# Two-layer transformer mixing latent attention, stick-breaking attention, RWKV and FFN

A Trainium2 kernel in Tile, and a series of changes to it. Each change is traced through the code, then its result is given.

For each layer the kernel projects `x` into query, key, value and RWKV features, runs RWKV in chunks of 64, then interleaves four attention generators, two each of `mla` and `stick`, through the sorted list `seq`. Fp32 operands are split into a rounded part and a remainder, and `mm3` sums three products of them in PSUM. Each attention block computes scores on the tensor engine, weights on the scalar and vector engines (in `stick` on gpsimd too), transposes the weights into `wt4`, multiplies by `V` and stores its rows to `mixd` in DRAM. Tiles take slots of a tag at their first write, tiles of a tag in code order, and semaphores are derived from the tile accesses. The output projection then reads `mixd` back, and the FFN follows it.

## The inputs

The reference program's inputs, by name, type and shape:

~~~text
x: float32 [1, 1024, 1024]
w_in: float32 [2, 1024, 2912]
mla_q_norm: float32 [2, 192]
mla_w_uq: float32 [2, 192, 384]
mla_kv_norm: float32 [2, 128]
mla_w_ukv: float32 [2, 128, 512]
rwkv_mu: float32 [2, 1792]
rwkv_w0: float32 [2, 512]
rwkv_w2: float32 [2, 64, 512]
rwkv_a0: float32 [2, 512]
rwkv_a2: float32 [2, 64, 512]
rwkv_g2: float32 [2, 128, 512]
rwkv_k_k: float32 [2, 512]
rwkv_k_a: float32 [2, 512]
rwkv_r_k: float32 [2, 8, 64]
rwkv_gn_g: float32 [2, 512]
rwkv_gn_b: float32 [2, 512]
w_o: float32 [2, 1024, 1024]
ln1_g: float32 [2, 1024]
ln1_b: float32 [2, 1024]
ffn_w_up: float32 [2, 1024, 5632]
ffn_conv_w: float32 [2, 3, 2816]
ffn_conv_b: float32 [2, 2816]
ffn_w_down: float32 [2, 2816, 1024]
ln2_g: float32 [2, 1024]
ln2_b: float32 [2, 1024]
~~~

## The kernel

This version passes the check below. Parts that the changes do not touch are left out, as marked.

~~~python
import math
from contextlib import ExitStack
import numpy as np
import concourse.bass as bass
import concourse.tile as tile
from concourse import mybir
from concourse.masks import make_identity, make_causal_mask
F32 = mybir.dt.float32
F32R = mybir.dt.float32r
AF = mybir.ActivationFunctionType
ALU = mybir.AluOpType
AX = mybir.AxisListType
PSUM = bass.MemoryType.PSUM
DRAM = bass.MemoryType.DRAM
P = 128
S = 1024
D = 1024
L = 2
KT = D // P
NT = S // P
IN_COLS = 2912
SBQ, SBK, SBV = 0, 256, 512
CQ, CKV, KROPE = 768, 960, 1088
RW = 1120
RWKV_COLS = 1792
DFF = 2816
NF = DFF // P
C = 64
NCH = S // C
HC = NCH // 2
W2 = HC * C
ALPHA = (2 * L) ** 0.25
LN_EPS = 1e-5
RMS_EPS = 1e-6
GN_EPS = 64e-5
EC = math.exp(-0.5)
SPLIT_MLA = (0, 0)
SPLIT_STICK = (0, 4)
MLA_AHEAD = 4
STREAM_ORDER = (-3, 0, 0, 1)
Y_LAG = 2
PRIORITY = {
    "wload": 100,
    "x_transpose": 20,
    "ln_apply": -30,
    "mla_prep": -10,
    "av_store": 10,
    "rw_prep": 20,
    "rw_chain_q": 80,
    "w_transpose": -10,
    "rw_chain_y2": -60,
    "rw_chain_s": 40,
    "mix_load": -10,
}
def prioritized(f):
    off = PRIORITY[f.__name__]
    def g(self, *a, **kw):
        with self.tc.high_priority(offset=off):
            return f(self, *a, **kw)
    return g
class Body:
    def __init__(self, ctx, tc, a):
        self.ctx, self.tc, self.nc, self.a = ctx, tc, tc.nc, a
        self.n = 0
        self.ptags = {}
        self.rot = 0
        self.sq = 0
        self.sn = self.kn = 0
    def nm(self, s):
        self.n += 1
        return f"{s}_{self.n}"
    def pool(self, ctx, name, bufs=1, **kw):
        return ctx.enter_context(self.tc.tile_pool(name=self.nm(name), bufs=bufs, **kw))
    def t(self, pool, shape, tag, dt=F32, bufs=None):
        kw = {} if bufs is None else {"bufs": bufs}
        return pool.tile(shape, dt, tag=tag, name=self.nm(tag), **kw)
    def psum(self, ctx, **tags):
        ps = self.pool(ctx, "psum", space=PSUM)
        for t, (w, b) in tags.items():
            self.ptags[t] = (ps, w, b)
    def pst(self, tag):
        ps, w, b = self.ptags[tag]
        return self.t(ps, [P, w], "ps" + tag, bufs=b)
    def mm_ps(self):
        return self.pst("mm")
    def ps1(self):
        return self.pst("ps")
    def ps2(self):
        self.rot = (self.rot + 1) % 4
        return self.pst(("pa", "py", "pa", "pq")[self.rot])
    def constants(self):
        nc, ctx = self.nc, self.ctx
        self.cp = cp = self.pool(ctx, "const")
        self.dr = self.pool(ctx, "dram", space=DRAM)
        self.ident = self.t(cp, [P, P], "ident")
        make_identity(nc, self.ident)
        self.identr = self.t(cp, [P, P], "identr", F32R)
        nc.vector.tensor_copy(self.identr, self.ident)
        self.negm = self.t(cp, [P, P], "negm", F32R)
        with ExitStack() as c:
# ... lines 101 to 105 left out
        with ExitStack() as c:
# ... lines 107 to 110 left out
            nc.vector.tensor_copy(self.bonesr, b)
            nc.vector.scalar_tensor_tensor(self.cent, b, -1.0 / 64, self.ident, op0=ALU.mult, op1=ALU.add)
        self.ones = self.t(cp, [P, 1], "ones")
        nc.vector.memset(self.ones, 1.0)
        self.onesr = self.t(cp, [P, P], "onesr", F32R)
        nc.vector.tensor_copy(self.onesr, self.ones.to_broadcast([P, P]))
        self.maskA = self.t(cp, [P, P], "maskA")
        nc.vector.memset(self.maskA, 1.0)
        for r in range(2):
# ... lines 120 to 171 left out
    def pp(self, name, i=0):
        c = self.off[name] + i
        return self.pv[:, 0, c : c + 1]
    def split(self, hi, lo, src, eng=None):
        self.nc.scalar.copy(hi, src)
        (eng or self.nc.vector).tensor_tensor(lo, src, hi.bitcast(F32), op=ALU.subtract)
    def mm3(self, out, lh, ll, rh, rl, start, stop):
        mm = self.nc.tensor.matmul
        mm(out, lh, rh, start=start, stop=False)
        mm(out, lh, rl, start=False, stop=False)
        mm(out, ll, rh, start=False, stop=stop)
    @prioritized
    def x_transpose(self, xt, i, tag="ps"):
        nc = self.nc
        for q in range(2):
            pt = self.pst(tag)
            for k in range(4):
                kk = 4 * q + k
                nc.tensor.transpose(pt[:, k * P : k * P + P], xt[:, kk * P : kk * P + P], self.ident)
            src = pt.rearrange("p (k t) -> p k t", t=P)
            sl = (slice(None), slice(4 * q, 4 * q + 4), slice(i * P, i * P + P))
            self.split(self.xTh[sl], self.xTl[sl], src)
    def new_xT(self, pool):
        self.xTh = self.t(pool, [P, KT, S], "xTh", F32R)
        self.xTl = self.t(pool, [P, KT, S], "xTl", F32R)
    def wtile(self, src, k=True, bufs=2):
        raw = self.t(self.wp, [P, S], "raw", bufs=2)
        hi = self.t(self.wp, [P, S], "whi" if k else "wdh", F32R, bufs=bufs)
        lo = self.t(self.wp, [P, S], "wlo" if k else "wdl", F32R, bufs=bufs)
        return raw, hi, lo
    @prioritized
    def wload(self, src, segs, eng=None):
        nc = self.nc
        raw, hi, lo = self.wtile(src)
        v = src.rearrange("(k p) c -> p k c", p=P)
        k3 = lambda t: t.rearrange("p (k c) -> p k c", c=P)
        o = 0
        for c0, n in segs:
            nc.sync.dma_start(k3(raw)[:, :, o : o + n], v[:, :, c0 : c0 + n])
            o += n
        self.split(hi, lo, raw, eng)
        return k3(hi), k3(lo)
    def proj_h(self, hi, lo, h):
        pt = self.mm_ps()
        s = slice(h * 512, h * 512 + 512)
        for k in range(KT):
            self.mm3(pt, hi[:, k, :], lo[:, k, :], self.xTh[:, k, s], self.xTl[:, k, s], k == 0, k == KT - 1)
        return pt
    def proj_copy(self, hi, lo, d):
        for h in range(2):
            self.nc.scalar.copy(d[:, h * 512 : h * 512 + 512], self.proj_h(hi, lo, h))
    def proj_T(self, hi, lo):
        pt = self.mm_ps()
        for h in range(2):
            s = slice(h * 512, h * 512 + 512)
            for k in range(KT):
                self.mm3(pt[:, s], hi[:, k, :], lo[:, k, :], self.xTh[:, k, s], self.xTl[:, k, s], k == 0, k == KT - 1)
        return pt
    def proj_sb(self, l, pool, step):
        nc, W = self.nc, self.a["w_in"][l]
        for j in range(2):
            for base, dst in ((SBQ, self.sqd), (SBK, self.skd)):
                hi, lo = self.wload(W, [(base + j * P, P)], nc.gpsimd)
                d = self.t(pool, [P, S], "pst", bufs=4)
                self.proj_copy(hi, lo, d)
                nc.sync.dma_start(dst[j], d)
                step(4)
        for j in range(2):
            hi, lo = self.wload(W, [(SBV + j * P, P)], nc.gpsimd)
            d = self.t(pool, [P, S], "pst", bufs=4)
            self.proj_copy(hi, lo, d)
            o = self.t(pool, [P, S], "pst", bufs=4)
            for q in range(2):
                pt = self.ps2()
                for i in range(4):
                    ii = 4 * q + i
                    nc.tensor.transpose(pt[:, i * P : i * P + P], d[:, ii * P : ii * P + P], self.ident)
                nc.vector.tensor_copy(o[:, q * 512 : q * 512 + 512], pt)
            step(4)
            nc.sync.dma_start(self.svd[j], o.rearrange("p (i v) -> p i v", v=P))
    def proj_mla(self, l, pool):
        nc, W = self.nc, self.a["w_in"][l]
        mc = []
        for j, segs in enumerate(([(CQ, P)], [(CQ + 128, 64), (KROPE, 64)], [(CKV, P)])):
            hi, lo = self.wload(W, segs)
            d = self.t(pool, [P, S], "pst", bufs=4)
            self.proj_copy(hi, lo, d)
            mc.append(d)
        return mc
    def proj_rw(self, l, j, pool, tag, eng=None):
        nc, W = self.nc, self.a["w_in"][l]
        hi, lo = self.wload(W, [(RW + j * P, P)], eng)
        d = self.t(pool, [P, S], tag, bufs=4 if tag == "pst" else 1)
        mu = self.pp("rwkv_mu", j)
        cl = self.t(self.cp, [P, 1], "shc", bufs=4)
        for h in range(2):
            o = h * 512
            ps = self.proj_h(hi, lo, h)
            nc.scalar.activation(d[:, o : o + 512], ps, AF.Identity, scale=self.om[:, j : j + 1])
            if h:
                nc.vector.tensor_tensor(d[:, o : o + 1], d[:, o : o + 1], cl, op=ALU.add)
            else:
                nc.vector.tensor_scalar(cl, ps[:, 511:512], mu, None, op0=ALU.mult)
            nc.vector.scalar_tensor_tensor(d[:, o + 1 : o + 512], ps[:, :511], mu, d[:, o + 1 : o + 512], op0=ALU.mult, op1=ALU.add)
        return d
    def attn_out(self, wt, nb, V, av):
        for j in range(nb):
            self.nc.tensor.matmul(av, V[:, j, :], wt[:, j, :], start=j == 0, stop=j == nb - 1)
    def pieces(self, LL):
        if LL <= 512:
            return [(0, LL)]
        n = 384 if LL == 640 else 512
        return [(0, n), (n, LL)]
    @prioritized
    def w_transpose(self, wt, w, nb, tag="av"):
        nc = self.nc
        for j0 in range(0, nb, 4):
            n = min(4, nb - j0)
            pt = self.pst(tag)
            for j in range(n):
                nc.tensor.transpose(pt[:, j * P : j * P + P], w[:, (j0 + j) * P : (j0 + j + 1) * P], self.ident)
            nc.scalar.copy(wt[:, j0 : j0 + n, :].rearrange("p a b -> p (a b)"), pt[:, : n * P])
        return wt
    def stick(self, wp, ip, hp):
        for pr in range(2):
            if hp == 0:
                self.sv = self.t(wp, [P, NT, P], "mv")
                self.nc.sync.dma_start(self.sv, self.svd[pr])
            V = self.sv
            qk = self.stick_qk(wp, pr, hp)
            for i in range(NT)[:: 1 - 2 * pr]:
                self.stick_block(i, pr, hp, qk, V, wp, ip)
                yield
    def stick_qk(self, wp, pr, hp):
        nc = self.nc
        rq, rk = (self.t(self.pp_, [P, S], "pst", bufs=4) for _ in range(2))
        hr = slice(hp * 64, hp * 64 + 64)
        for h in range(2):
            nc.sync.dma_start(rq[h * 64 : h * 64 + 64], self.sqd[pr][hr])
            nc.sync.dma_start(rk[h * 64 : h * 64 + 64], self.skd[pr][hr])
        q2, k2, kl = (self.t(wp, [P, S], f"{n}{hp}", F32R, bufs=1) for n in ("qh", "kh", "kl"))
        nc.scalar.copy(q2, rq)
        nc.scalar.copy(k2, rk)
        self.lo4(q2, rq, q2, slice(64, 128), SPLIT_STICK[pr])
        self.lo4(kl, rk, k2, slice(0, 128), SPLIT_STICK[pr])
        return q2, k2, kl
    def lo4(self, lo, src, hi, r, n):
        eng = self.nc.gpsimd if n else self.nc.vector
        w = S // max(n, 1)
        for o in range(0, S, w):
            s = slice(o, o + w)
            eng.tensor_tensor(lo[r, s], src[r, s], hi[r, s].bitcast(F32), op=ALU.subtract)
    def stick_block(self, i, pr, hp, qk, V, wp, ip):
        nc = self.nc
        mm = nc.tensor.matmul
        q2, k2, kl = qk
        nb, LL = i + 1, (i + 1) * P
        qs = slice(i * P, i * P + P)
        be = self.t(wp, [P, S], "mexp", bufs=3)
        n = self.sn = self.sn + 1
        self.kn += 1
        kp = self.kp3[self.kn % 3]
        for u, (a0, a1) in enumerate(self.pieces(LL)):
            self.sq = 1 - self.sq
            s = self.pst(("py", "pq")[self.sq])[:, : a1 - a0]
            mm(s, q2[:, qs], k2[:, a0:a1], start=True, stop=False)
            mm(s, q2[:, qs], kl[:, a0:a1], start=False, stop=True)
            nc.scalar.activation(be[:, a0:a1], s, AF.Tanh, scale=0.0625)
        self.stick_post(be, kp, i, LL, nb, n, V, hp, pr, wp)
    def stick_post(self, be, kp, i, LL, nb, n, V, hp, pr, wp):
        nc = self.nc
        dg = be[:, i * P : LL]
        nc.gpsimd.affine_select(out=dg, in_=dg, pattern=[[-1, P]], base=0, channel_multiplier=1, compare_op=ALU.is_gt, fill=-1.0)
        nc.vector.tensor_scalar(kp[:, : LL - 1], be[:, 1:LL], -0.5, 0.5, op0=ALU.mult, op1=ALU.add)
        kv = kp[:, : LL - 1][:, ::-1]
        nc.vector.tensor_tensor_scan(kv, kv, self.ones.to_broadcast([P, LL - 1]), 1.0, op0=ALU.mult, op1=ALU.mult)
        nc.vector.scalar_tensor_tensor(be[:, :LL], be[:, :LL], 1.0, kp[:, :LL], op0=ALU.add, op1=ALU.mult)
        wt = self.w_transpose(self.wt4[:, n % 6], be, nb, "pa")
        self.av_store(wt, nb, V, hp, self.mixd[pr], i, wp, "pa", 0.5)
    @prioritized
    def av_store(self, wt, nb, V, hp, dst, i, wp, tag, sc=1.0):
        nc = self.nc
        hr = slice(hp * 64, hp * 64 + 64)
        av = self.pst(tag)[:, :P]
        self.attn_out(wt, nb, V, av)
        ot = self.t(wp, [P, P], "avo", bufs=2)
        nc.scalar.mul(ot[hr], av[hr], sc)
        nc.sync.dma_start(dst[hr, i * P : i * P + P], ot[hr])
    def exact2(self, ps, st, src, tp, rows=slice(0, P)):
        hi, lo = (self.t(tp, [P, W2], n, F32R) for n in ("sh", "sl"))
        self.split(hi[rows], lo[rows], src)
        return lambda start, stop: (
            self.nc.tensor.matmul(ps, st, hi[rows], start=start, stop=False),
            self.nc.tensor.matmul(ps, st, lo[rows], start=False, stop=stop),
        )
    @prioritized
    def mla_prep(self, l, mc, kp, wp):
        nc, a = self.nc, self.a
        ip = self.ip
        wr = self.t(kp, [P, 1280], "wr")
# ... lines 372 to 389 left out
        A = self.t(ip, [P, 6, S], "Aa", F32R)
        mh, ml = [A[:, j] for j in range(3)], [A[:, 3 + j] for j in range(3)]
        def rms(js, n, gcol):
# ... lines 393 to 398 left out
            for s in halves:
                ps = self.ps2()
                for j, (q, rows) in enumerate(sqs):
                    self.exact2(ps, self.onesr[:rows, :], q[:rows, s], wp, slice(0, rows))(j == 0, j == len(sqs) - 1)
                nc.scalar.activation(r[:, s], ps, AF.Ln, scale=1.0 / n, bias=self.rmse)
            nc.scalar.activation(r, r, AF.Exp, scale=-0.5)
            for i, (j, rows) in enumerate(js):
                t = mc[j]
                nc.vector.scalar_tensor_tensor(t[:rows], t[:rows], self.pp(gcol, i)[:rows], r[:rows], op0=ALU.mult, op1=ALU.mult)
# ... lines 408 to 440 left out
        for i in range(0, NT, 2):
            V = self.t(wp, [P, 2, 256], "mvs")
# ... lines 443 to 456 left out
    def mla(self, wp, hp):
        nc = self.nc
        r96 = slice(0, 96)
        for pr in range(2):
            if hp == 0:
                self.mv = self.t(wp, [P, NT, P], "mv")
                nc.sync.dma_start(self.mv, self.mvd[pr])
            V = self.mv
            rq, rk = (self.t(self.pp_, [P, S], "pst", bufs=4) for _ in range(2))
            nc.sync.dma_start(rq[r96], self.mqd[2 * pr + hp])
            nc.sync.dma_start(rk[r96], self.mkd[2 * pr + hp])
            qh, ql, kh, kl = (self.t(wp, [P, S], f"{n}{hp}", F32R, bufs=1) for n in ("qh", "ql", "kh", "kl"))
            eng = nc.gpsimd if pr else None
            for h, lo, r in ((kh, kl, rk), (qh, ql, rq)):
                nc.scalar.copy(h[r96], r[r96])
                self.lo4(lo, r, h, r96, SPLIT_MLA[pr])
            for i in range(NT)[:: 1 - 2 * pr]:
                self.mla_block(i, pr, hp, (qh[r96], ql[r96], kh[r96], kl[r96]), V, wp)
                yield
    def mla_block(self, i, pr, hp, qk, V, wp):
        nc = self.nc
        sc = 96 ** -0.5
        qh, ql, kh, kl = qk
        nb, LL = i + 1, (i + 1) * P
        qs = slice(i * P, i * P + P)
        st = self.t(wp, [P, 12], "mst", bufs=4)
        e = self.t(wp, [P, S], "mexp", bufs=3)
        pcs = self.pieces(LL)
        n = len(pcs)
        for u, (a0, a1) in enumerate(pcs):
            sp = self.pst("sc")
            s = sp[:, : a1 - a0]
            last = u == n - 1
            self.mm3(s, qh[:, qs], ql[:, qs], kh[:, a0:a1], kl[:, a0:a1], True, not last)
            if last:
                nc.tensor.matmul(sp[:, a1 - a0 - P : a1 - a0], self.identr, self.negm, start=False, stop=True)
            c = lambda o, u=u: st[:, o + u : o + u + 1]
            nc.vector.reduce_max(c(0), s, axis=AX.X)
            if u:
                nc.vector.tensor_scalar(c(2), c(0), -sc, st[:, 2:3], op0=ALU.mult, op1=ALU.min)
            else:
                nc.vector.tensor_scalar(c(2), c(0), -sc, None, op0=ALU.mult)
            nc.scalar.activation(e[:, a0:a1], s, AF.Exp, scale=sc, bias=c(2), accum_out=c(4))
        self.mla_post(st, e, pcs, n, nb, sc, pr, hp, i, V, wp)
    def mla_post(self, st, e, pcs, n, nb, sc, pr, hp, i, V, wp):
        nc = self.nc
        if n == 1:
            nc.vector.reciprocal(st[:, 6:7], st[:, 4:5])
        else:
            nc.scalar.activation(st[:, 7:8], st[:, 0:1], AF.Exp, scale=sc, bias=st[:, 3:4])
            nc.vector.scalar_tensor_tensor(st[:, 5:6], st[:, 4:5], st[:, 7:8], st[:, 5:6], op0=ALU.mult, op1=ALU.add)
            nc.vector.reciprocal(st[:, 6:7], st[:, 5:6])
        for u, (a0, a1) in enumerate(pcs):
            if u < n - 1:
                nc.vector.tensor_scalar(e[:, a0:a1], e[:, a0:a1], st[:, 7:8], st[:, 6:7], op0=ALU.mult, op1=ALU.mult)
            else:
                nc.vector.tensor_scalar(e[:, a0:a1], e[:, a0:a1], st[:, 6:7], None, op0=ALU.mult)
        self.sn += 1
        wt = self.w_transpose(self.wt4[:, self.sn % 6], e, nb)
        self.av_store(wt, nb, V, hp, self.mixd[2 + pr], i, wp, "av")
    def q2(self, tp):
        return self.t(tp, [P, W2], "q2", bufs=self.q2n)
    def q4(self, tp):
        return self.t(tp, [P, S], "q4", bufs=self.q4n)
    def bsum(self, ps, src, tp):
        hi, lo = (self.t(tp, [P, W2], "q2", F32R, bufs=self.q2n) for _ in range(2))
        self.split(hi, lo, src)
        self.nc.tensor.matmul(ps, self.bonesr, hi, start=True, stop=False)
        self.nc.tensor.matmul(ps, self.bonesr, lo, start=False, stop=True)
    @prioritized
    def rw_prep(self, ft, k, w2a2, tp):
        nc = self.nc
        fc = slice(ft * P, ft * P + P)
        om = self.om
        tw, ta = self.t(self.tpa, [P, S], "tw"), self.t(self.tpa, [P, S], "ta")
        kk = self.t(self.tpa, [P, S], "kk")
        halves = (slice(0, 512), slice(512, 1024))
        for rows, dst, o in ((slice(0, 64), tw, 22), (slice(64, 128), ta, 26)):
            for s in halves:
                ps = self.ps2()
                self.mm3(ps, w2a2[0][rows, fc], w2a2[1][rows, fc], self.lora[0][rows, s], self.lora[1][rows, s], True, True)
                nc.scalar.activation(dst[:, s], ps, AF.Tanh, scale=0.5, bias=om[:, o + ft : o + ft + 1])
        nc.scalar.activation(kk, k, AF.Square, scale=self.pp("rwkv_k_k", ft))
        for s in halves:
            ps = self.ps2()
# ... lines 542 to 544 left out
        nc.scalar.activation(kk, kk, AF.Exp, scale=-0.5)
        nc.vector.scalar_tensor_tensor(kk, k, self.pp("rwkv_k_k", ft), kk, op0=ALU.mult, op1=ALU.mult)
        return tw, ta, kk
    def rw_stage1(self, ft, hf, rkv, prep, Aa, tp):
        nc = self.nc
        tk = slice(hf * W2, hf * W2 + W2)
        pr_, pk, pvv = (t[:, tk] for t in rkv)
        L_, av, kk = (t[:, tk] for t in prep)
        ps1 = self.ps2
        Vz = self.Vz[0]
        Vt = Vz.rearrange("p (j x) -> p j x", x=2 * P)[:, :, C : C + P]
        c3 = lambda t: t.rearrange("p (c i) -> p c i", i=C)
        pv4 = lambda t: t.rearrange("p (j e i) -> p j e i", e=2, i=C)
        G, iG = self.q2(tp), self.q2(tp)
        nc.vector.tensor_scalar(L_, L_, 1.0, None, op0=ALU.add)
        nc.vector.tensor_tensor_scan(L_, self.m01, L_, 0.0, op0=ALU.mult, op1=ALU.add)
        nc.scalar.activation(G, L_, AF.Exp, scale=-0.5 * EC)
        nc.scalar.activation(iG, L_, AF.Exp, scale=0.5 * EC)
        nc.gpsimd.tensor_copy(self.Gc[:, hf * HC : hf * HC + HC, ft], c3(G)[:, :, C - 1])
        AR = self.q4(tp).rearrange("p (a j e i) -> p a j e i", a=2, e=2, i=C)
        BK = self.q4(tp).rearrange("p (j e x i) -> p j e x i", e=2, x=2, i=C)
        kk4, G4, iG4 = pv4(kk), pv4(G), pv4(iG)
        for e in range(2):
            s_ = 1 - e
            nc.vector.scalar_tensor_tensor(AR[:, 0, :, s_, 1:C], kk4[:, :, e, 1:C], -1.0, G4[:, :, e, 0 : C - 1], op0=ALU.mult, op1=ALU.mult)
            nc.vector.tensor_scalar(AR[:, 0, :, s_, 0:1], kk4[:, :, e, 0:1], -1.0, None, op0=ALU.mult)
            nc.gpsimd.tensor_tensor(AR[:, 1, :, s_, :], pv4(pr_)[:, :, e, :], G4[:, :, e, :], op=ALU.mult)
        nc.sync.dma_start(self.ard[4 * hf : 4 * hf + 4, :, ft].rearrange("j p t -> p j t"), AR[:, 1].rearrange("p j e i -> p j (e i)"))
        nc.vector.scalar_tensor_tensor(kk, av, 1.0, kk, op0=ALU.add, op1=ALU.mult)
        for e in range(2):
            nc.vector.scalar_tensor_tensor(BK[:, :, 1 - e, 1 - e, :], kk4[:, :, e, :], 0.5, iG4[:, :, e, :], op0=ALU.mult, op1=ALU.mult)
        nc.scalar.activation(av, av, AF.Identity, scale=self.om[:, 18 + ft : 19 + ft], bias=self.om[:, 14 + ft : 15 + ft])
        nc.vector.tensor_tensor(av, av, pk, op=ALU.mult)
        for e in range(2):
            nc.vector.tensor_tensor(BK[:, :, 1 - e, e, :], pv4(av)[:, :, e, :], iG4[:, :, e, :], op=ALU.mult)
        nc.vector.scalar_tensor_tensor(av, pr_, self.pp("rwkv_r_k", ft), av, op0=ALU.mult, op1=ALU.mult)
        ps = ps1()
        self.bsum(ps, av, tp)
        bv = self.q2(tp)
        nc.vector.tensor_tensor(bv, ps, pvv, op=ALU.mult)
        nc.sync.dma_start(self.bvd[4 * hf : 4 * hf + 4, :, ft].rearrange("j p t -> p j t"), bv.rearrange("p (j t) -> p j t", t=P))
        flat = lambda t: t.rearrange("p a i -> p (a i)")
        for g in range(2):
            js = slice(2 * g, 2 * g + 2)
            RB = self.t(tp, [P, 2, 4, P], "RB", bufs=2)
            X = self.t(tp, [P, 2, 2, P], "X", bufs=2)
            pt = ps1()
            for q in range(2):
                j = 2 * g + q
                nc.tensor.transpose(pt[:, q * P : q * P + P], flat(AR[:, 0, j]), self.ident)
                nc.tensor.matmul(pt[:, (2 + q) * P : (3 + q) * P], pvv[:, j * P : j * P + P], self.cent, start=True, stop=True)
            pa = pt[:, 0:256].rearrange("p (q h k) -> p h q k", q=2, h=2)
            for h in range(2):
                nc.scalar.copy(X[:, h, :, h * C : h * C + C], pa[:, h])
            nc.scalar.copy(Vt[:, js, :], pt[:, 256:512].rearrange("p (q v) -> p q v", q=2))
            pb = ps1()
            for cc in range(4):
                nc.tensor.transpose(pb[:, cc * P : cc * P + P], flat(BK[:, 2 * g + cc // 2, cc % 2]), self.ident)
            pbv = pb.rearrange("p (c h k) -> p h c k", c=4, h=2)
            nc.scalar.copy(RB[:, :, :, C:P], pbv)
            for h in range(2):
                hr = slice(h * C, h * C + C)
                pA = ps1()
                for cc in range(4):
                    nc.tensor.matmul(pA[:, cc * P : cc * P + P], flat(BK[hr, 2 * g + cc // 2, cc % 2]), AR[hr, :, 2 * g + cc // 2, cc % 2, :], start=True, stop=True)
                pAv = pA.rearrange("p (c x) -> p c x", x=P)
                mk = self.maskA
                nc.vector.tensor_tensor(Aa[:, h, HC * hf + 4 * g : HC * hf + 4 * g + 4, :], pAv[:, :, 0:C], mk[:, None, 0:C].to_broadcast([P, 4, C]), op=ALU.mult)
                nc.vector.tensor_tensor(RB[:, h, :, 0:C], pAv[:, :, C:P], mk[:, None, C:P].to_broadcast([P, 4, C]), op=ALU.mult)
            pkv = ps1()[:, :256].rearrange("p (h q v) -> p h q v", h=2, q=2)
            for h in range(2):
                for q in range(2):
                    j = 2 * g + q
                    for e in range(2):
                        kr = slice(64 - 64 * e, 128 - 64 * e)
                        orow = slice(64 * e, 64 * e + 64)
                        nc.tensor.matmul(pkv[orow, h, q, :], Aa[kr, h, HC * hf + 2 * j + e, :], Vt[kr, j, h * C : h * C + C], start=True, stop=True)
            for h in range(2):
                nc.scalar.copy(X[:, h, :, C - h * C : P - h * C], pkv[:, h])
            gj = slice(4 * hf + 2 * g, 4 * hf + 2 * g + 2)
            RBv = RB.rearrange("p h (j e) x -> p h j (e x)", e=2)
            for h in range(2):
                nc.sync.dma_start(self.rbd[gj, :, 2 * ft + h].rearrange("j p x -> p j x"), RBv[:, h])
                nc.sync.dma_start(self.xxd[gj, :, 2 * ft + h].rearrange("j p x -> p j x"), X[:, h])
        for e in range(2):
            kr = slice(64 - 64 * e, 128 - 64 * e)
            for h in range(2):
                nc.sync.dma_start(self.psd[4 * hf : 4 * hf + 4, kr, 2 * ft + h, e, :].rearrange("j p x -> p j x"), Vz.rearrange("p (j h x) -> p j h x", h=2, x=P)[kr, :, h, :])
    def rw_inv(self, st, tp, Aa):
        nc = self.nc
        v32 = lambda t: t.rearrange("p (a b) -> p a b", b=32)
        LA = v32(self.t(tp, [P, S], "LA"))
        T = v32(self.t(tp, [P, S], "T"))
        pd = self.t(tp, [P, S], "pd")
        M = self.t(tp, [P, 16, 16], "M")
        nc.gpsimd.memset(T, 0.0)
        Tf = T.rearrange("p a b -> p (a b)")
        nc.gpsimd.memset(Tf[:, 0:1024:33], 1.0)
        Af = Aa.rearrange("p h (j e) x -> p (h j) e x", e=2)
        for q in range(4):
            r = slice(32 * q, 32 * q + 32)
            x0 = 32 * (q % 2)
            nc.vector.transpose(LA[r], Af[r, :, q // 2, x0 : x0 + 32].rearrange("p f t -> p t f"))
            if q % 2:
                yield
        blk = lambda ap, off, dims: bass.AP(tensor=ap.tensor, offset=ap.offset + off, ap=[list(ap.ap[0])] + [list(d) for d in dims])
        mul = lambda o, x, y: nc.vector.tensor_tensor(o, x, y, op=ALU.mult)
        red = lambda o, x: nc.vector.tensor_reduce(o, x, axis=AX.X, op=ALU.add)
        for t in range(1, 16):
            pr = pd[:, : 2 * t * t].rearrange("p (b j i) -> p b j i", b=2, j=t)
            mul(pr, blk(LA, t * 32, [[528, 2], [0, t], [1, t]]), blk(T, 0, [[528, 2], [1, t], [32, t]]))
            red(blk(T, t * 32, [[528, 2], [1, t]]), pr)
            if t % 3 == 0:
                yield
        for j0 in range(0, 16, 4):
            ni = 16 - j0
            pr = pd[:, : 16 * 4 * ni].rearrange("p (t j i) -> p t j i", t=16, j=4)
            mul(pr, blk(LA, 512 + j0, [[32, 16], [0, 4], [1, ni]]), blk(T, j0 * 32 + j0, [[0, 16], [1, 4], [32, ni]]))
            red(M[:, :, j0 : j0 + 4], pr)
            yield
        for t0 in range(0, 16, 4):
            ni = t0 + 4
            pr = pd[:, : 4 * 16 * ni].rearrange("p (t j i) -> p t j i", t=4, j=16)
            mul(pr, blk(T, (16 + t0) * 32 + 16, [[32, 4], [0, 16], [1, ni]]), blk(M, 0, [[0, 4], [1, 16], [16, ni]]))
            red(blk(T, (16 + t0) * 32, [[32, 4], [1, 16]]), pr)
            yield
# ... lines 671 to 684 left out
        Z = Aa.rearrange("p h (j e) x -> p (h j) (e x)", e=2)
# ... lines 686 to 715 left out
    def rw_chain_state(self, kp):
        nc = self.nc
        self.S_ = []
        for b in range(4):
            s_ = self.t(kp, [P, 2, 2, C], f"S{b}")
            nc.gpsimd.memset(s_, 0.0)
            nc.gpsimd.tensor_copy(s_[64:128, :, 0, :], self.ident[64:128, None, 64:128].to_broadcast([64, 2, 64]))
            nc.gpsimd.tensor_copy(s_[0:64, :, 1, :], self.ident[0:64, None, 0:64].to_broadcast([64, 2, 64]))
            self.S_.append(s_)
# ... lines 725 to 741 left out
    def rw_chain_q(self, st, j, tp):
# ... lines 743 to 745 left out
        RB = self.t(self.tl, [P, 4, 2, P], "RBl", bufs=2)
        PS = self.t(self.tl, [P, 4, 2, P], "PSl", bufs=2)
# ... lines 748 to 753 left out
        QC = self.t(tp, [P, 2, 2, 2, P], "QC", bufs=2)
# ... lines 755 to 790 left out
    def rw_chain_y1(self, pY, tp):
        nc = self.nc
        yq = self.t(tp, [P, 4, C], "yq")
        vs = self.t(tp, [P, 4], "vs", bufs=Y_LAG + 1)
        py4 = pY.rearrange("p f h v -> p (f h) v")
        ys = self.t(tp, [P, 4, C], "ys", bufs=Y_LAG + 1)
        nc.scalar.copy(ys, py4)
        nc.scalar.activation(yq, ys, AF.Square)
        nc.vector.tensor_reduce(vs, yq, axis=AX.X, op=ALU.add)
        nc.vector.tensor_scalar(vs, vs, 1.0 / C, GN_EPS, op0=ALU.mult, op1=ALU.add)
        nc.gpsimd.tensor_tensor(vs, vs, self.mhalf[:, 0:4], op=ALU.pow)
        return ys, vs
# ... lines 803 to 839 left out
    def bcast(self, pool, src, tag):
        t = self.t(pool, [P, D], tag)
        self.nc.sync.dma_start(t, src[None, :].to_broadcast([P, D]))
        return t
    @prioritized
    def mix_load(self, i):
        s = slice(i * P, i * P + P)
        k3 = lambda t: t.rearrange("p (k c) -> p k c", c=P)
        mr, mh, ml = (k3(t) for t in self.wtile(None))
        self.nc.sync.dma_start(mr, self.mixd.rearrange("k p t -> p k t")[:, :, s])
        self.split(mh, ml, mr)
        return mh, ml
    def oproj(self, l, wr, nxt, side, cm, other, xsrc, co, cx):
        nc, a = self.nc, self.a
        with cm:
# ... lines 855 to 887 left out
            W = a["ffn_w_up"][l]
# ... lines 889 to 895 left out
        return pre
    def proj_half(self, pt, w, h):
        s = slice(h * 512, h * 512 + 512)
        for k in range(KT):
            self.mm3(pt[:, s], w[0][:, k, :], w[1][:, k, :], self.xTh[:, k, s], self.xTl[:, k, s], k == 0, k == KT - 1)
    def wo_load(self, l, k):
        if k in (0, 1, 6, 7):
            t = self.t(self.wp, [P, D], "raw", bufs=2)
        else:
            t = self.t(self.pp_, [P, D], "pst", bufs=4)
        self.nc.sync.dma_start(t, self.a["w_o"][l][k * P : k * P + P, :])
        return t
    def ffn(self, l, side, pre):
        nc, a = self.nc, self.a
        W, Wd = a["ffn_w_up"][l], a["ffn_w_down"][l]
        with ExitStack() as c:
# ... lines 912 to 921 left out
            for f in range(NF):
# ... lines 923 to 950 left out
                G = len(group)
# ... lines 952 to 974 left out
            if l < L - 1:
                for o, i in outs:
                    self.x_transpose(o, i, "mt")
    def phase_a(self, l, side, other, lp, co, cc):
        nc, a = self.nc, self.a
        c2 = ExitStack()
# ... lines 981 to 1006 left out
        def step(n):
            for _ in range(n):
                if inv is not None:
                    next(inv, None)
# ... lines 1011 to 1038 left out
        def cstep(n):
            next(ch, None)
# ... lines 1041 to 1043 left out
    def run(self):
# ... lines 1045 to 1052 left out
        self.rbd = dd("rbd", [NT, P, 8, 2 * P])
        self.xxd = dd("xxd", [NT, P, 8, P])
        self.psd = dd("psd", [NT, P, 8, 2, P])
        self.ard, self.bvd = (dd(n, [NT, P, 4, P]) for n in ("ard", "bvd"))
# ... lines 1057 to 1072 left out
        for l in range(L):
            side, other = sides[l % 2], sides[1 - l % 2]
            self.pv, self.off, self.om = self.prm[l]
            xsrc = a["x"] if l == 0 else self.xd
            co, cp = ExitStack(), ExitStack()
            lp = self.pool(co, "gc", side=other)
            self.Gc = self.t(lp, [P, NCH, 4], "Gc")
            self.psum(cp, pa=(512, 2), py=(512, 1), pq=(512, 1))
            with ExitStack() as c:
                self.psum(c, mm=(512, 3))
                self.psum(c, pi=(512, 1))
                cc = ExitStack()
                self.phase_a(l, side, other, lp, co, cc)
            cx.close()
            cm = ExitStack()
            self.wq = self.pool(cm, "wq", side=side)
            with ExitStack() as c:
                self.psum(c, sc=(512, 2), av=(512, 2))
                aw = self.pool(c, "attn", bufs=2, side=side)
                ms = [self.mla(aw, hp) for hp in range(2)]
                self.wt4 = self.t(self.ip, [P, 6, NT, P], "Aa")
                self.kp3 = [self.t(self.ip, [P, S], n) for n in ("LA", "T", "pd")]
                for t in self.kp3:
                    nc.gpsimd.memset(t, 0.0)
                for _ in range(MLA_AHEAD):
                    next(ms[0])
                cc.close()
                self.w0h = self.t(self.wq, [P, 2, D], "w0h", F32R)
                self.w0l = self.t(self.wq, [P, 2, D], "w0l", F32R)
                aw3 = self.pool(c, "attn3", bufs=2, side=other)
                st = [self.stick(aw3, self.ip, hp) for hp in range(2)]
                seq = sorted([(t + o, n, g) for n, (g, o) in enumerate(zip((ms[0], st[0], ms[1], st[1]), STREAM_ORDER)) for t in range(17)], key=lambda x: x[:2])
                for _, _, g in seq:
                    next(g, None)
                nxt = self.mix_load(NT - 1)
                wr = [self.wo_load(l, k) for k in range(6)]
                for k in range(2):
                    self.split(self.w0h[:, k], self.w0l[:, k], wr[k], nc.gpsimd)
            cp.close()
            with ExitStack() as c:
                self.psum(c, ps=(512, 2), mt=(512, 2))
                self.psum(c, mm=(S, 2))
                cx = ExitStack()
                pre = self.oproj(l, wr, nxt, side, cm, other, xsrc, co, cx)
                self.ffn(l, side, pre)
        cx.close()
_INS = ['x', 'w_in', 'mla_q_norm', 'mla_w_uq', 'mla_kv_norm', 'mla_w_ukv', 'rwkv_mu', 'rwkv_w0', 'rwkv_w2', 'rwkv_a0', 'rwkv_a2',
        'rwkv_g2', 'rwkv_k_k', 'rwkv_k_a', 'rwkv_r_k', 'rwkv_gn_g', 'rwkv_gn_b', 'w_o', 'ln1_g', 'ln1_b', 'ffn_w_up', 'ffn_conv_w',
        'ffn_conv_b', 'ffn_w_down', 'ln2_g', 'ln2_b']
def rope_consts():
    inv = (1.0 / (np.float32(10000.0) ** (np.arange(0, 32, 2, dtype=np.float32) / np.float32(32)))).astype(np.float32)
    ang = (np.arange(S, dtype=np.float32)[None, :] * inv[:, None]).astype(np.float32)
    c, s = np.cos(ang).astype(np.float32), np.sin(ang).astype(np.float32)
    return np.tile(np.concatenate([c, c]), (4, 1)), np.tile(np.concatenate([-s, s]), (4, 1))
def build(tc, a):
    with ExitStack() as ctx:
        Body(ctx, tc, a).run()
def kernel(**inputs):
    import concourse.bacc as _bacc
    from concourse.bass_utils import run_bass_kernel_spmd as _run
    nc = _bacc.Bacc("TRN2", target_bir_lowering=False, num_devices=1)
    arrays, a = {}, {}
    named = {n: np.ascontiguousarray(inputs[n]) for n in _INS}
    named["rope_cos"], named["rope_sin"] = (np.ascontiguousarray(t) for t in rope_consts())
    for n, v in named.items():
        arrays[f"in_{n}_dram"] = v
        a[n] = nc.dram_tensor(f"in_{n}_dram", v.shape, mybir.dt.from_np(v.dtype), kind="ExternalInput").ap()
    a["x"] = a["x"][0]
    out = nc.dram_tensor("out_0_dram", (1, S, D), F32, kind="ExternalOutput").ap()
# ... lines 1142 to 1147 left out
~~~

## The check

Each version is built for the chip and then run in the instruction-level simulator with its race detector on. The run must end, and the outputs must be finite and agree with the reference within bounds. A version can fail by a data race (a PSUM bank conflict among them), a semaphore race, a deadlock, NaN or inf, wrong values, a read of memory that it has not written, or a refusal by the build. The simulator fills memory that was never written with NaN and refuses most reads of bytes that still belong to an earlier tile. Tile gives a tile its slot at its first write; tiles of one tag take their slots in the order in which the code first writes them, while other ready work may be reordered; a deadlock over slots is found when the kernel is built.

## Change 1, to the kernel above

~~~diff
--- before.py
+++ after.py
@@ -335,7 +335,7 @@
             self.sq = 1 - self.sq
             s = self.pst(("py", "pq")[self.sq])[:, : a1 - a0]
             mm(s, q2[:, qs], k2[:, a0:a1], start=True, stop=False)
-            mm(s, q2[:, qs], kl[:, a0:a1], start=False, stop=True)
+            mm(s, q2[0:64, qs], kl[0:64, a0:a1], start=False, stop=True)
             nc.scalar.activation(be[:, a0:a1], s, AF.Tanh, scale=0.0625)
         self.stick_post(be, kp, i, LL, nb, n, V, hp, pr, wp)
     def stick_post(self, be, kp, i, LL, nb, n, V, hp, pr, wp):
~~~

The second matmul of `stick_block` now contracts only partitions 0 to 63 of `q2` and `kl` instead of all 128. Two things are to be checked: whether the scores in `s` stay within bounds without the product of rows 64 to 127 of `q2` and `kl`, and whether the 64-row matmul accumulates onto every element of `s` that the first matmul started.

`stick_qk` loads the head's 64 rows twice, into partitions 0 to 63 and 64 to 127 of `rq` and `rk`. `nc.scalar.copy(q2, rq)` rounds all of `q2`, and `lo4` then replaces rows 64 to 127 by the rounding remainder. `k2` holds the rounded key in both halves and `kl` the key's remainder in both. The first matmul therefore sums rounded query and query remainder times rounded key. Over 64 rows the second adds rounded query times key remainder. What falls away is remainder times remainder, the product that `mm3` also leaves out of its three, so `s` keeps the accuracy of the other matmuls.

Only the contraction is narrower. `q2[0:64, qs]` still has 128 columns and `kl[0:64, a0:a1]` still has `a1 - a0`, so the output is again all 128 partitions of `s` over the same columns. The Trainium skill's page "PSUM — Partial Sum Buffer" states that a matmul without the first flag adds where the written-bit is set. The `start=True` matmul set it for exactly these elements, so each receives both sums.

Verdict: it passes the check.

Result: the version passed the check.

## Change 2, to the kernel above

~~~diff
--- before.py
+++ after.py
@@ -584,10 +584,11 @@
         nc.vector.tensor_tensor(bv, ps, pvv, op=ALU.mult)
         nc.sync.dma_start(self.bvd[4 * hf : 4 * hf + 4, :, ft].rearrange("j p t -> p j t"), bv.rearrange("p (j t) -> p j t", t=P))
         flat = lambda t: t.rearrange("p a i -> p (a i)")
+        RBs = [self.t(tp, [P, 2, 4, P], "RB", bufs=2) for _ in range(2)]
+        Xs = [self.t(tp, [P, 2, 2, P], "X", bufs=2) for _ in range(2)]
         for g in range(2):
             js = slice(2 * g, 2 * g + 2)
-            RB = self.t(tp, [P, 2, 4, P], "RB", bufs=2)
-            X = self.t(tp, [P, 2, 2, P], "X", bufs=2)
+            RB, X = RBs[g], Xs[g]
             pt = ps1()
             for q in range(2):
                 j = 2 * g + q
~~~

In `rw_stage1` both `RB` tiles and both `X` tiles are now requested before the loop over `g`, and each pass picks its own from `RBs` and `Xs`. Two things are to be checked: whether the first writes to the tiles of tags `RB` and `X` come in an order that two slots each can serve, and whether each pass stores to `rbd` and `xxd` the tiles it filled.

The first write to an `X` tile is `nc.scalar.copy(X[:, h, :, h * C : h * C + C], pa[:, h])`, and to an `RB` tile `nc.scalar.copy(RB[:, :, :, C:P], pbv)`. Both lines stand inside the loop over `g`. A slot is taken at the first write, not at the request, so tag `RB` sees `RBs[0]` and then `RBs[1]`, and tag `X` sees `Xs[0]` and then `Xs[1]`. One call uses two tiles of each tag and each tag has two slots. The next call's first tile needs a slot whose last readers are the `rbd` or `xxd` stores of this call, which come earlier in the code. No first write waits on later work.

`RB, X = RBs[g], Xs[g]` binds two distinct tiles per pass. In that pass `RB` receives columns `C:P` from `pbv` and `0:C` from the mask product, and `X` receives one half from `pa` and the other from `pkv` for each `h`. The stores at `gj`, which is built from the same `g`, read `RBv` and `X` in that pass, so each row of `rbd` and `xxd` gets the tile filled for it.

Verdict: it passes the check.

Result: the version passed the check.

## Change 3, on top of change 1

~~~diff
--- before.py
+++ after.py
@@ -274,9 +274,9 @@
                 nc.vector.tensor_scalar(cl, ps[:, 511:512], mu, None, op0=ALU.mult)
             nc.vector.scalar_tensor_tensor(d[:, o + 1 : o + 512], ps[:, :511], mu, d[:, o + 1 : o + 512], op0=ALU.mult, op1=ALU.add)
         return d
-    def attn_out(self, wt, nb, V, av):
+    def attn_out(self, wt, nb, V, hcol, av, hp):
         for j in range(nb):
-            self.nc.tensor.matmul(av, V[:, j, :], wt[:, j, :], start=j == 0, stop=j == nb - 1)
+            self.nc.tensor.matmul(av[hp * 64 : hp * 64 + 64, :], V[:, j, hcol : hcol + 64], wt[:, j, :], start=j == 0, stop=j == nb - 1)
     def pieces(self, LL):
         if LL <= 512:
             return [(0, LL)]
@@ -353,7 +353,7 @@
         nc = self.nc
         hr = slice(hp * 64, hp * 64 + 64)
         av = self.pst(tag)[:, :P]
-        self.attn_out(wt, nb, V, av)
+        self.attn_out(wt, nb, V, hp * 64, av, hp)
         ot = self.t(wp, [P, P], "avo", bufs=2)
         nc.scalar.mul(ot[hr], av[hr], sc)
         nc.sync.dma_start(dst[hr, i * P : i * P + P], ot[hr])
~~~

`attn_out` now multiplies only the 64 columns of `V` that belong to the head and writes only the matching 64 partitions of `av`. Two things are to be checked: whether `av_store` reads only rows of `av` that these matmuls wrote, and whether columns `hcol` to `hcol + 64` of `V` yield the values that rows `hr` held before.

The matmul writes `av[hp * 64 : hp * 64 + 64, :]`, which is partitions 0 to 63 for `hp` 0 and 64 to 127 for `hp` 1, over all 128 columns of the slice. `av_store` sets `hr = slice(hp * 64, hp * 64 + 64)` and reads `av[hr]` in `nc.scalar.mul(ot[hr], av[hr], sc)`. The store then reads `ot[hr]`. All three ranges are the same 64 partitions, so the unwritten half of `av` has no reader. The flags stay `start=j == 0` and `stop=j == nb - 1`, so the `nb` products accumulate on those partitions from a fresh start.

A matmul's output row r is column r of its stationary operand multiplied with the moving one. With `V[:, j, :]` as stationary operand, row r of `av` was column r of `V` against `wt[:, j, :]`. The call passes `hp * 64` as `hcol`, so `V[:, j, hcol : hcol + 64]` holds columns `hp * 64` to `hp * 64 + 63`, and their products land at the output start `hp * 64`. Rows `hr` therefore hold the sums over `j` that they held before.

Verdict: it passes the check.

Result: the version passed the check.

## Change 4, on top of change 3

~~~diff
--- before.py
+++ after.py
@@ -313,7 +313,7 @@
         nc.scalar.copy(q2, rq)
         nc.scalar.copy(k2, rk)
         self.lo4(q2, rq, q2, slice(64, 128), SPLIT_STICK[pr])
-        self.lo4(kl, rk, k2, slice(0, 128), SPLIT_STICK[pr])
+        self.lo4(kl, rk, k2, slice(0, 64), SPLIT_STICK[pr])
         return q2, k2, kl
     def lo4(self, lo, src, hi, r, n):
         eng = self.nc.gpsimd if n else self.nc.vector
~~~

The `lo4` call that fills `kl` in `stick_qk` now writes partitions 0 to 63 only. Two things are to be checked: whether every read of `kl` in `stick_block` stays within partitions 0 to 63, and whether the `lo4` calls still write all of `kl` and `q2` that the matmuls need in both the vector and the gpsimd split.

In the version it starts from, `kl` is passed from `stick_qk` to `stick_block`, and its one reader is `mm(s, q2[0:64, qs], kl[0:64, a0:a1], start=False, stop=True)`. That matmul contracts partitions 0 to 63. The preceding one reads `q2[:, qs]` and `k2[:, a0:a1]`, which does not involve `kl`. No instruction reads partitions 64 to 127 of this `kl`, so leaving them unwritten harms no reader.

`lo4` computes `w = S // max(n, 1)` and steps `o` through `range(0, S, w)`. With `SPLIT_STICK[0]` equal to 0 the vector engine writes one piece of 1024 columns. With `SPLIT_STICK[1]` equal to 4 gpsimd writes four pieces of 256. Both cover columns 0 to 1023 on the partitions of `r`, here 0 to 63, so every `kl[0:64, a0:a1]` is complete. `nc.scalar.copy(q2, rq)` writes all 128 partitions of `q2`, and the separate call with `slice(64, 128)` still replaces its upper half by the remainder. `k2` is written whole by its own copy, so each operand is there.

Verdict: it passes the check.

Result: the version passed the check.

## Change 5, to the kernel above

~~~diff
--- before.py
+++ after.py
@@ -37,14 +37,15 @@
 SPLIT_MLA = (0, 0)
 SPLIT_STICK = (0, 4)
 MLA_AHEAD = 4
-STREAM_ORDER = (-3, 0, 0, 1)
+STREAM_ORDER = (-2, 0, -2, 1)
 Y_LAG = 2
 PRIORITY = {
     "wload": 100,
     "x_transpose": 20,
     "ln_apply": -30,
     "mla_prep": -10,
-    "av_store": 10,
+    "stick_out": 10,
+    "mla_out": 10,
     "rw_prep": 20,
     "rw_chain_q": 80,
     "w_transpose": -10,
@@ -66,6 +67,7 @@
         self.rot = 0
         self.sq = 0
         self.sn = self.kn = 0
+        self.pairs = {}
     def nm(self, s):
         self.n += 1
         return f"{s}_{self.n}"
@@ -274,9 +276,15 @@
                 nc.vector.tensor_scalar(cl, ps[:, 511:512], mu, None, op0=ALU.mult)
             nc.vector.scalar_tensor_tensor(d[:, o + 1 : o + 512], ps[:, :511], mu, d[:, o + 1 : o + 512], op0=ALU.mult, op1=ALU.add)
         return d
-    def attn_out(self, wt, nb, V, av):
-        for j in range(nb):
-            self.nc.tensor.matmul(av, V[:, j, :], wt[:, j, :], start=j == 0, stop=j == nb - 1)
+    def attn_out(self, wt, bnds, V, hp, av):
+        hc = slice(hp * 64, hp * 64 + 64)
+        last = None
+        for u, (b0, b1) in enumerate(bnds):
+            for j in range(b0, b1):
+                m = self.nc.tensor.matmul(av[:, u * 64 : u * 64 + 64], wt[:, j, :], V[:, j, hc], start=j == b0, stop=j == b1 - 1)
+                if last is not None and j == b0:
+                    self.tc.add_manual_dep(m.ins, last.ins.name, mybir.DependencyInfo(mybir.DependencyClass.NoSync, mybir.DependencyReason.DATA), reason="one accumulation at a time in a bank")
+                last = m
     def pieces(self, LL):
         if LL <= 512:
             return [(0, LL)]
@@ -347,16 +355,30 @@
         nc.vector.tensor_tensor_scan(kv, kv, self.ones.to_broadcast([P, LL - 1]), 1.0, op0=ALU.mult, op1=ALU.mult)
         nc.vector.scalar_tensor_tensor(be[:, :LL], be[:, :LL], 1.0, kp[:, :LL], op0=ALU.add, op1=ALU.mult)
         wt = self.w_transpose(self.wt4[:, n % 6], be, nb, "pa")
-        self.av_store(wt, nb, V, hp, self.mixd[pr], i, wp, "pa", 0.5)
+        self.stick_out(wt, nb, V, hp, pr, i, wp)
     @prioritized
-    def av_store(self, wt, nb, V, hp, dst, i, wp, tag, sc=1.0):
-        nc = self.nc
-        hr = slice(hp * 64, hp * 64 + 64)
-        av = self.pst(tag)[:, :P]
-        self.attn_out(wt, nb, V, av)
-        ot = self.t(wp, [P, P], "avo", bufs=2)
-        nc.scalar.mul(ot[hr], av[hr], sc)
-        nc.sync.dma_start(dst[hr, i * P : i * P + P], ot[hr])
+    def stick_out(self, wt, nb, V, hp, pr, i, wp):
+        av = self.pst("pa")
+        self.attn_out(wt, [(0, nb)], V, hp, av)
+        ot = self.pair_tile(("s", pr, i), wp)
+        self.nc.scalar.mul(ot[:, hp * 64 : hp * 64 + 64], av[:, 0:64], 0.5)
+        self.pair_store(("s", pr, i), self.mixd[pr], i, wp, "pa")
+    def pair_tile(self, key, wp):
+        if key not in self.pairs:
+            self.pairs[key] = [self.t(wp, [P, P], "avo", bufs=4), 0]
+        return self.pairs[key][0]
+    def pair_store(self, key, dst, i, wp, tag):
+        nc = self.nc
+        pair = self.pairs[key]
+        pair[1] += 1
+        if pair[1] < 2:
+            return
+        del self.pairs[key]
+        pt = self.pst(tag)[:, :P]
+        nc.tensor.transpose(pt, pair[0], self.ident)
+        o = self.t(wp, [P, P], "avt", bufs=2)
+        nc.scalar.copy(o, pt)
+        nc.sync.dma_start(dst[:, i * P : i * P + P], o)
     def exact2(self, ps, st, src, tp, rows=slice(0, P)):
         hi, lo = (self.t(tp, [P, W2], n, F32R) for n in ("sh", "sl"))
         self.split(hi[rows], lo[rows], src)
@@ -499,21 +521,27 @@
             nc.scalar.activation(e[:, a0:a1], s, AF.Exp, scale=sc, bias=c(2), accum_out=c(4))
         self.mla_post(st, e, pcs, n, nb, sc, pr, hp, i, V, wp)
     def mla_post(self, st, e, pcs, n, nb, sc, pr, hp, i, V, wp):
-        nc = self.nc
+        self.sn += 1
+        wt = self.w_transpose(self.wt4[:, self.sn % 6], e, nb)
+        self.mla_out(wt, st, pcs, n, sc, V, pr, hp, i, wp)
+    @prioritized
+    def mla_out(self, wt, st, pcs, n, sc, V, pr, hp, i, wp):
+        nc = self.nc
+        av = self.pst("av")
+        self.attn_out(wt, [(a0 // P, a1 // P) for a0, a1 in pcs], V, hp, av)
+        ot = self.pair_tile(("m", pr, i), wp)
+        hc = slice(hp * 64, hp * 64 + 64)
         if n == 1:
             nc.vector.reciprocal(st[:, 6:7], st[:, 4:5])
+            nc.scalar.mul(ot[:, hc], av[:, 0:64], st[:, 6:7])
         else:
             nc.scalar.activation(st[:, 7:8], st[:, 0:1], AF.Exp, scale=sc, bias=st[:, 3:4])
             nc.vector.scalar_tensor_tensor(st[:, 5:6], st[:, 4:5], st[:, 7:8], st[:, 5:6], op0=ALU.mult, op1=ALU.add)
             nc.vector.reciprocal(st[:, 6:7], st[:, 5:6])
-        for u, (a0, a1) in enumerate(pcs):
-            if u < n - 1:
-                nc.vector.tensor_scalar(e[:, a0:a1], e[:, a0:a1], st[:, 7:8], st[:, 6:7], op0=ALU.mult, op1=ALU.mult)
-            else:
-                nc.vector.tensor_scalar(e[:, a0:a1], e[:, a0:a1], st[:, 6:7], None, op0=ALU.mult)
-        self.sn += 1
-        wt = self.w_transpose(self.wt4[:, self.sn % 6], e, nb)
-        self.av_store(wt, nb, V, hp, self.mixd[2 + pr], i, wp, "av")
+            nc.vector.tensor_tensor(st[:, 7:8], st[:, 7:8], st[:, 6:7], op=ALU.mult)
+            nc.scalar.mul(ot[:, hc], av[:, 64:128], st[:, 6:7])
+            nc.vector.scalar_tensor_tensor(ot[:, hc], av[:, 0:64], st[:, 7:8], ot[:, hc], op0=ALU.mult, op1=ALU.add)
+        self.pair_store(("m", pr, i), self.mixd[2 + pr], i, wp, "av")
     def q2(self, tp):
         return self.t(tp, [P, W2], "q2", bufs=self.q2n)
     def q4(self, tp):
@@ -1094,8 +1122,8 @@
                 self.kp3 = [self.t(self.ip, [P, S], n) for n in ("LA", "T", "pd")]
                 for t in self.kp3:
                     nc.gpsimd.memset(t, 0.0)
-                for _ in range(MLA_AHEAD):
-                    next(ms[0])
+                for t in range(MLA_AHEAD):
+                    next(ms[t % 2])
                 cc.close()
                 self.w0h = self.t(self.wq, [P, 2, D], "w0h", F32R)
                 self.w0l = self.t(self.wq, [P, 2, D], "w0l", F32R)
~~~

Attention outputs are now computed untransposed, normalised after the matmul, collected by head pair in `avo` tiles, and transposed before one store, with the streams reordered. Two things are to be checked: whether four `avo` slots cover the pairs open at once under `STREAM_ORDER` and `MLA_AHEAD`, and whether the two accumulations in one bank of `av` keep each other's partial sums intact.

The loop over `MLA_AHEAD` calls `next(ms[t % 2])`, so both heads issue blocks 0 and 1 in turn. With equal offsets of -2, each step of `seq` that issues a block of `ms[0]` then also issues the same block of `ms[1]`, and one `("m", pr, i)` pair is open at a time. `st[0]` has offset 0 and `st[1]` offset 1, so block t opens before block t - 1 is completed, and two `("s", pr, i)` pairs are open. The two kinds draw `avo` from different pools, `aw` and `aw3`, with four slots each, so no pair waits on later code.

For two pieces `attn_out` sums into `av[:, 0:64]` and then into `av[:, 64:128]`. `add_manual_dep` ties the second group's first matmul to the first group's last, so the groups do not interleave. The second `start` clears the bank's written-bits, but the Trainium skill's page "PSUM — Partial Sum Buffer" states that it leaves the data. The finished sum in columns 0 to 63 stays and no later matmul touches it. `mla_out` then weights the halves by `st[:, 7:8]` and `st[:, 6:7]`.

Verdict: it passes the check.

Result: the version passed the check.

## Change 6, on top of change 2

~~~diff
--- before.py
+++ after.py
@@ -274,9 +274,9 @@
                 nc.vector.tensor_scalar(cl, ps[:, 511:512], mu, None, op0=ALU.mult)
             nc.vector.scalar_tensor_tensor(d[:, o + 1 : o + 512], ps[:, :511], mu, d[:, o + 1 : o + 512], op0=ALU.mult, op1=ALU.add)
         return d
-    def attn_out(self, wt, nb, V, av):
+    def attn_out(self, wt, nb, V, hcol, av, hp):
         for j in range(nb):
-            self.nc.tensor.matmul(av, V[:, j, :], wt[:, j, :], start=j == 0, stop=j == nb - 1)
+            self.nc.tensor.matmul(av[hp * 64 : hp * 64 + 64, :], V[:, j, hcol : hcol + 64], wt[:, j, :], start=j == 0, stop=j == nb - 1)
     def pieces(self, LL):
         if LL <= 512:
             return [(0, LL)]
@@ -313,7 +313,7 @@
         nc.scalar.copy(q2, rq)
         nc.scalar.copy(k2, rk)
         self.lo4(q2, rq, q2, slice(64, 128), SPLIT_STICK[pr])
-        self.lo4(kl, rk, k2, slice(0, 128), SPLIT_STICK[pr])
+        self.lo4(kl, rk, k2, slice(0, 64), SPLIT_STICK[pr])
         return q2, k2, kl
     def lo4(self, lo, src, hi, r, n):
         eng = self.nc.gpsimd if n else self.nc.vector
@@ -353,7 +353,7 @@
         nc = self.nc
         hr = slice(hp * 64, hp * 64 + 64)
         av = self.pst(tag)[:, :P]
-        self.attn_out(wt, nb, V, av)
+        self.attn_out(wt, nb, V, hp * 64, av, hp)
         ot = self.t(wp, [P, P], "avo", bufs=2)
         nc.scalar.mul(ot[hr], av[hr], sc)
         nc.sync.dma_start(dst[hr, i * P : i * P + P], ot[hr])
@@ -601,32 +601,39 @@
             pb = ps1()
             for cc in range(4):
                 nc.tensor.transpose(pb[:, cc * P : cc * P + P], flat(BK[:, 2 * g + cc // 2, cc % 2]), self.ident)
-            pbv = pb.rearrange("p (c h k) -> p h c k", c=4, h=2)
-            nc.scalar.copy(RB[:, :, :, C:P], pbv)
+            nc.scalar.copy(RB[:, :, :, C:P], pb.rearrange("p (c h k) -> p h c k", c=4, h=2))
+        mk = self.maskA
+        pAs = [[ps1() for h in range(2)] for g in range(2)]
+        for g in range(2):
+            for cc in range(4):
+                for h in range(2):
+                    hr = slice(h * C, h * C + C)
+                    nc.tensor.matmul(pAs[g][h][:, cc * P : cc * P + P], flat(BK[hr, 2 * g + cc // 2, cc % 2]), AR[hr, :, 2 * g + cc // 2, cc % 2, :], start=True, stop=True)
             for h in range(2):
-                hr = slice(h * C, h * C + C)
-                pA = ps1()
-                for cc in range(4):
-                    nc.tensor.matmul(pA[:, cc * P : cc * P + P], flat(BK[hr, 2 * g + cc // 2, cc % 2]), AR[hr, :, 2 * g + cc // 2, cc % 2, :], start=True, stop=True)
-                pAv = pA.rearrange("p (c x) -> p c x", x=P)
-                mk = self.maskA
+                pAv = pAs[g][h].rearrange("p (c x) -> p c x", x=P)
                 nc.vector.tensor_tensor(Aa[:, h, HC * hf + 4 * g : HC * hf + 4 * g + 4, :], pAv[:, :, 0:C], mk[:, None, 0:C].to_broadcast([P, 4, C]), op=ALU.mult)
-                nc.vector.tensor_tensor(RB[:, h, :, 0:C], pAv[:, :, C:P], mk[:, None, C:P].to_broadcast([P, 4, C]), op=ALU.mult)
-            pkv = ps1()[:, :256].rearrange("p (h q v) -> p h q v", h=2, q=2)
+                nc.vector.tensor_tensor(RBs[g][:, h, :, 0:C], pAv[:, :, C:P], mk[:, None, C:P].to_broadcast([P, 4, C]), op=ALU.mult)
+        pks = [ps1() for e in range(2)]
+        for g in range(2):
             for h in range(2):
                 for q in range(2):
-                    j = 2 * g + q
                     for e in range(2):
+                        j = 2 * g + q
                         kr = slice(64 - 64 * e, 128 - 64 * e)
-                        orow = slice(64 * e, 64 * e + 64)
-                        nc.tensor.matmul(pkv[orow, h, q, :], Aa[kr, h, HC * hf + 2 * j + e, :], Vt[kr, j, h * C : h * C + C], start=True, stop=True)
-            for h in range(2):
-                nc.scalar.copy(X[:, h, :, C - h * C : P - h * C], pkv[:, h])
+                        o = ((g * 2 + h) * 2 + q) * C
+                        nc.tensor.matmul(pks[e][64 * e : 64 * e + 64, o : o + C], Aa[kr, h, HC * hf + 2 * j + e, :], Vt[kr, j, h * C : h * C + C], start=True, stop=True)
+        for e in range(2):
+            er = slice(64 * e, 64 * e + 64)
+            pkv = pks[e].rearrange("p (g h q v) -> p g h q v", g=2, h=2, q=2)
+            for g in range(2):
+                for h in range(2):
+                    nc.scalar.copy(Xs[g][er, h, :, C - h * C : P - h * C], pkv[er, g, h])
+        for g in range(2):
             gj = slice(4 * hf + 2 * g, 4 * hf + 2 * g + 2)
-            RBv = RB.rearrange("p h (j e) x -> p h j (e x)", e=2)
+            RBv = RBs[g].rearrange("p h (j e) x -> p h j (e x)", e=2)
             for h in range(2):
                 nc.sync.dma_start(self.rbd[gj, :, 2 * ft + h].rearrange("j p x -> p j x"), RBv[:, h])
-                nc.sync.dma_start(self.xxd[gj, :, 2 * ft + h].rearrange("j p x -> p j x"), X[:, h])
+                nc.sync.dma_start(self.xxd[gj, :, 2 * ft + h].rearrange("j p x -> p j x"), Xs[g][:, h])
         for e in range(2):
             kr = slice(64 - 64 * e, 128 - 64 * e)
             for h in range(2):
~~~

`rw_stage1` is split into passes that share `RBs`, `Xs`, `pAs` and `pks`; `attn_out` computes one head's rows, and `lo4` fills `kl` on partitions 0 to 63. Two things are to be checked: whether the tiles in `pAs` and `pks` obtain slots of `pa`, `py` and `pq` without a cyclic wait, and whether `stick_block` reads only written partitions of `kl`.

`ps2` advances `rot` by one and picks from `("pa", "py", "pa", "pq")`, so four consecutive requests are two `pa` tiles, one `py` and one `pq`. That equals the slots in `pa=(512, 2), py=(512, 1), pq=(512, 1)`. The four tiles of `pAs` wait only for the copies out of `pt` and `pb`, and the two of `pks` only for the mask products that read `pAs`. All those readers come earlier in the code, so no circle of slots forms.

The only write to the `kl` of `stick_qk` is now `lo4` with `slice(0, 64)`. For `pr` 0 and `hp` 0 that is one vector instruction on partitions 0 to 63. `stick_block` still issues `mm(s, q2[:, qs], kl[:, a0:a1], start=False, stop=True)` over 128 partitions. At block 0 of `st[0]` it reads `kl[64:128, 0:128]`, which nothing has written since the tile of tag `kl0` took its slot. Those bytes are what the space held before, and the simulator refuses the read. On a chip the leftovers, multiplied by the query remainder in `q2[64:128]`, would be added to `s`.

Verdict: it reads memory that it has not written, or goes out of bounds.

Result: the version read memory that it had not written, or went out of bounds.

~~~text
RuntimeError: Attempt to read data for sbuf tensor kl0_897_5279 (id: 537) accessed memory that's potentially conflicting with
  - RBl_793_4850 (line 76, 
~~~

## Change 7, on top of change 3

~~~diff
--- before.py
+++ after.py
@@ -313,7 +313,7 @@
         nc.scalar.copy(q2, rq)
         nc.scalar.copy(k2, rk)
         self.lo4(q2, rq, q2, slice(64, 128), SPLIT_STICK[pr])
-        self.lo4(kl, rk, k2, slice(0, 128), SPLIT_STICK[pr])
+        self.lo4(kl, rk, k2, slice(0, 64), SPLIT_STICK[pr])
         return q2, k2, kl
     def lo4(self, lo, src, hi, r, n):
         eng = self.nc.gpsimd if n else self.nc.vector
@@ -335,7 +335,7 @@
             self.sq = 1 - self.sq
             s = self.pst(("py", "pq")[self.sq])[:, : a1 - a0]
             mm(s, q2[:, qs], k2[:, a0:a1], start=True, stop=False)
-            mm(s, q2[0:64, qs], kl[0:64, a0:a1], start=False, stop=True)
+            mm(s, q2[:, qs], kl[:, a0:a1], start=False, stop=True)
             nc.scalar.activation(be[:, a0:a1], s, AF.Tanh, scale=0.0625)
         self.stick_post(be, kp, i, LL, nb, n, V, hp, pr, wp)
     def stick_post(self, be, kp, i, LL, nb, n, V, hp, pr, wp):
~~~

The `lo4` call for `kl` now writes partitions 0 to 63, and the second matmul of `stick_block` again takes all partitions of `q2` and `kl`. Two things are to be checked: whether every partition of `kl` that this matmul reads has been written, and whether the products accumulated in `s` are those the scores need.

`stick_qk` writes `kl` through one call, `self.lo4(kl, rk, k2, slice(0, 64), SPLIT_STICK[pr])`. For `pr` 0 the split is 0, so `lo4` emits a single vector subtraction over 1024 columns of partitions 0 to 63. No other line writes this tile. The matmul `mm(s, q2[:, qs], kl[:, a0:a1], start=False, stop=True)` contracts all 128 partitions. The first block of `st[0]` has `i` 0 and one piece `(0, 128)`, so it reads `kl[64:128, 0:128]` of the tile with tag `kl0`. Nothing has written those bytes since the tile took its slot, and they are what the space held before. The simulator refuses the read there.

`q2` holds the rounded query in rows 0 to 63 and the query remainder in rows 64 to 127. Rows 0 to 63 contribute the wanted product of rounded query and key remainder. Rows 64 to 127 contribute the query remainder times foreign data, which is no term of a score. Were the read let through, that sum would go on to the `AF.Tanh` and the weights.

Verdict: it reads memory that it has not written, or goes out of bounds.

Result: the version read memory that it had not written, or went out of bounds.

~~~text
RuntimeError: Attempt to read data for sbuf tensor kl0_897_5247 (id: 537) accessed memory that's potentially conflicting with
  - RBl_793_4818 (line 76, 
~~~

## Change 8, on top of change 5

~~~diff
--- before.py
+++ after.py
@@ -37,7 +37,7 @@
 SPLIT_MLA = (0, 0)
 SPLIT_STICK = (0, 4)
 MLA_AHEAD = 4
-STREAM_ORDER = (-2, 0, -2, 1)
+STREAM_ORDER = (-3, 0, 0, 1)
 Y_LAG = 2
 PRIORITY = {
     "wload": 100,
@@ -365,7 +365,7 @@
         self.pair_store(("s", pr, i), self.mixd[pr], i, wp, "pa")
     def pair_tile(self, key, wp):
         if key not in self.pairs:
-            self.pairs[key] = [self.t(wp, [P, P], "avo", bufs=4), 0]
+            self.pairs[key] = [self.t(wp, [P, P], "avo", bufs=3), 0]
         return self.pairs[key][0]
     def pair_store(self, key, dst, i, wp, tag):
         nc = self.nc
~~~

`STREAM_ORDER` becomes `(-3, 0, 0, 1)`, so `ms[0]` runs further ahead of `ms[1]`, and the `avo` tag gets three slots instead of four. Two things are to be checked: whether three `avo` slots suffice for the pairs open between the two heads' streams, and whether the `mst` tiles held until `mla_out` ends can be released in time for later blocks.

Blocks 0 and 1 of both heads are issued in turn and close their pairs. Offsets -3 and 0 then let `ms[0]` issue blocks 2, 3 and 4 alone, which fill the three `avo` slots of `aw`. At step 0 block 5 opens a fourth pair, and its first write of `ot` waits, holding one of two `av` slots. In the same step `ms[1]` issues block 2. Its transposes, its `av` and the pair's `pt` pass in turn through the other `av` slot, and it writes into the `ot` already open. `pair_store` transposes pair 2 and frees a slot for block 5. Each later step in which `ms[0]` still has a block pairs block k with block k - 3 alike. In `aw3` the stick heads lag one step and hold two slots of three.

An `mst` tile is first written by `reduce_max` and last read inside `mla_out` of its own block. Blocks 2 to 4 own `avo` slots, so their `mla_out` ends without `ms[1]`. Only the waiting block keeps its `mst` tile. The block of `ms[1]` that frees it takes a second of four, so it is never held up.

Verdict: it passes the check.

Result: the version passed the check.
